# A change to a kernel

A Trainium2 kernel in raw Bass. Each change is traced through the code before it is run; then its result is given, and at the end why.

## The inputs

From the reference program:

~~~python
D_MODEL = 1024
BATCH = 1
SEQ = 512
DEPTH = 1
GRID_W = 64
CTX_LEN = 256
MIX_W = D_MODEL
GDN_W = MIX_W // 2
GDN_DK = 128
GDN_DV = 128
GDN_HEADS = GDN_W // GDN_DV
SSM_W = MIX_W - GDN_W
SSM_HEADDIM = 64
SSM_HEADS = SSM_W // SSM_HEADDIM
SSM_GROUPS = 2
SSM_STATE = 128
SHORT_CONV = 3
CHUNK = 64
D_FF = ((8 * D_MODEL // 3 + 127) // 128) * 128
FFN_CONV = 3
EPS = 1e-6
GDN_SPLITS = (GDN_HEADS * GDN_DK, GDN_HEADS * GDN_DK, GDN_HEADS * GDN_DV, GDN_W, 2 * GDN_HEADS, 2 * GDN_HEADS)
SSM_SPLITS = (SSM_W, SSM_W, SSM_GROUPS * SSM_STATE, SSM_GROUPS * SSM_STATE, 2 * SSM_HEADS)
IN_DIM = sum(GDN_SPLITS) + sum(SSM_SPLITS)
GDN_CONV_CH = 2 * GDN_HEADS * GDN_DK + GDN_HEADS * GDN_DV
SSM_CONV_CH = SSM_W + 2 * SSM_GROUPS * SSM_STATE
DEPTH_2 = 2
Q_BLOCK = 128
N_A = DEPTH_2 // 2
N_B = DEPTH_2 - N_A
ALPHA = (2.0 * DEPTH_2) ** 0.25
BETA = (8.0 * DEPTH_2) ** -0.25
A_HEAD_DIM = 64
A_HEADS = D_MODEL // A_HEAD_DIM
LORA_W = 64
LORA_A = 64
LORA_G = 128
def setup_inputs(seed=0):
    out = dict(first_inputs(seed))
    for name, value in second_inputs(seed + 1).items():
        if name != "x":
            out[name + "_2"] = value
    return out
def setup_inputs(seed=0):
    import zlib
    import numpy as np
    out = dict(_drawn_inputs(seed))
    spreads = {}
    factors = {'ctx': 3.745,
     'c_ctx': 5.155,
     'b_ada': 3.844,
     'norm1_g': 2.746,
     'gdn_norm_g': 6.624,
     'ssm_conv_b': 7.277,
     'ssm_D': 35.432,
     'ssm_norm_g': 4.793,
     'norm2_g': 3.63,
     'ffn_conv_b': 8.0,
     'a_w1_2': 8.0,
     'a_w2_2': 8.0,
     'a_a0_2': 7.003,
     'a_k_k_2': 19.452,
     'a_k_a_2': 5.488,
     'a_lnx_g_2': 5.904,
     'a_lnx_b_2': 8.0,
     'b_subln_g_2': 5.179}
    for name, (base, spread) in spreads.items():
        noise = np.random.default_rng([zlib.crc32(name.encode()), seed]).standard_normal(out[name].shape)
        drawn = base * np.exp(spread * noise) if base else spread * noise
        out[name] = jnp.asarray(drawn.astype(out[name].dtype))
    for name, factor in factors.items():
        out[name] = (out[name] * factor).astype(out[name].dtype)
    return out
~~~

## The kernel

This version passes the check below. Parts that the changes do not touch are left out, as marked.

~~~python
from collections import namedtuple
from contextlib import ExitStack
import numpy as np
import concourse.bass as bass
from concourse import mybir
F32 = mybir.dt.float32
ALU = mybir.AluOpType
ACT = mybir.ActivationFunctionType
AX = mybir.AxisListType
def named(**items):
    return namedtuple("Named", list(items))(**items)
class Program:
# ... lines 13 to 15 left out
P = 128
D = 1024
KD = D // P
SEQ = 512
CTX = 256
TOK = SEQ + CTX
NCX = CTX // P
NC = TOK // P
# ... lines 24 to 36 left out
RING = 3
SLOT = 4096
VECS = [("norm1_g", 8), ("norm2_g", 8), ("final_g", 8), ("b_ada", 48), ("gdn_cw", 36), ("ssm_cw", 24),
# ... lines 40 to 46 left out
    at, out = 0, {}
# ... lines 48 to 53 left out
def const_matrices():
    p, f = np.arange(P)[:, None], np.arange(P)[None, :]
    spread = np.concatenate([np.broadcast_to(p == 32 * q, (P, P)) for q in range(4)], 1)
# ... lines 57 to 66 left out
def bucket_onehot():
# ... lines 68 to 70 left out
                 * np.float32(8)).astype(np.int32)
    b = np.where(rel > 0, 16, 0) + np.where(n < 8, n, np.minimum(large, 15))
# ... lines 73 to 83 stand in the diff
    order += [(part, i) for i in range(4) for part in ("down_a", "down_b")]
    order += [(w, i) for w in ("w_r", "w_k") for i in range(2)] + [("lora", 0)] + [("w_v", i) for i in range(2)]
    order += [("w_o", i) for i in range(2)]
# ... lines 87 to 91 left out
def build(nc, t, out):
    g = Program(nc, t, out)
    with ExitStack() as ctx:
        def sb(name, n):
            return ctx.enter_context(nc.sbuf_tensor(name, [P, n], F32))
        def sem(name):
            return ctx.enter_context(nc.semaphore(name))
        ring = sb("weight_ring", RING * SLOT)
        g.slots = [ring[:, i * SLOT:(i + 1) * SLOT] for i in range(RING)]
# ... lines 101 to 106 stand in the diff
        g.c = named(**{k: consts[:, a:a + n] for k, (a, n) in CONST_AT.items()})
        g.v = named(**{k: vecs[:, a:a + n] for k, (a, n) in VEC_AT.items()})
        g.consts, g.vecs = consts, vecs
        g.landed = [sem(f"weights_landed{i}") for i in range(RING)]
        g.acc_ready = sem("acc_ready")
        g.acc_free = sem("acc_free")
        g.ada_ready = sem("ada_ready")
        g.mod_staged = sem("mod_staged")
        g.mod_turned = sem("mod_turned")
        g.stored = sem("output_stored")
        g.groups = 0
        g.order = weight_order()
        g.release, groups, adas = [], 0, 0
# ... lines 120 to 127 left out
        g.used = 0
        for stage in STAGES:
            stage(g)
def view(g, at, *shape):
    n = int(np.prod(shape))
    v = g.arena[:, at:at + n]
    assert at + n <= 35712, (at, n)
    if len(shape) == 2:
        v = v.rearrange("p (a b) -> p a b", b=shape[1])
    if len(shape) == 3:
        v = v.rearrange("p (a b c) -> p a b c", b=shape[1], c=shape[2])
    return v
def stage_sems(g, ctx, *names):
    g.stage_no += 1
    sems = {n: ctx.enter_context(g.nc.semaphore(f"{n}_{g.stage_no}")) for n in names}
    def clear():
        for x in sems.values():
            g.nc.gpsimd.sem_clear(x)
    ctx.callback(clear)
    return named(**sems)
def stream_weights(g, sp, chunks, ahead=RING):
    end = min(g.used + chunks + ahead, len(g.order))
    for n in range(g.loaded, end):
        if n >= RING:
            sp.wait_ge(*g.release[n - RING])
        name, i = g.order[n]
        src = g.t[name][i]
        sp.dma_start(g.slots[n % RING][:, 0:src.shape[1]], src).then_inc(g.landed[n % RING], 16)
    g.loaded = end
# ... lines 157 to 164 left out
        for off, rhs, width in parts:
# ... lines 166 to 174 left out
def bcast(ap, axis, shape):
    return ap.unsqueeze(axis).to_broadcast(shape)
def group_sums(pe, banks, left, rows):
    for c in range(NC):
        mm = pe.matmul(banks[c // 4][32 * (c % 4):32 * (c % 4) + 32, 0:P], left[0],
                       rows[:, c * P:(c + 1) * P], start=left[1], stop=left[2], skip_group_check=True)
    return mm
# ... lines 182 to 188 stand in the diff
        sq = view(g, 12288, 3, TOK)
# ... lines 190 to 196 stand in the diff
        with nc.Block() as block:
# ... lines 198 to 240 stand in the diff
                act.wait_ge(s.var, 2)
                act.activation(inv[:, 0:P], inv[:, 0:P], ACT.Sqrt).then_inc(s.root, 1)
                act.activation(inv[0:64, P:2 * P], inv[0:64, P:2 * P], ACT.Sqrt).then_inc(s.root, 1)
            @block.vector
            def _(dve):
                dve.memset(cs[:, :, :], 0.0).then_inc(s.padded, 1)
                dve.wait_ge(s.sums, KD)
                parts = (inv[:, 0:P], inv[0:64, P:2 * P])
                for part, sums in zip(parts, (g.banks[0][:, 0:P], g.banks[3][0:64, 0:P])):
                    dve.tensor_scalar(part, sums, 1.0 / D, EPS, ALU.mult, ALU.add).then_inc(s.var, 1)
                for i, part in enumerate(parts):
                    dve.wait_ge(s.root, i + 1)
# ... lines 253 to 277 stand in the diff
    bank = g.banks[7]
    cols = slice((i % 4) * P, (i % 4 + 1) * P)
    for k in range(KD):
        for j in range(4):
# ... lines 282 to 295 stand in the diff
class Chain:
# ... lines 297 to 310 left out
def stage_in_proj(g):
    nc = g.nc
    tiles = []
    for name, n, both, at in (("k", 4, 1, 4), ("v", 4, 1, 8), ("q", 4, 0, 0)):
        tiles += [(name, i, both, g.v.gdn_cw, 12, at + i, None) for i in range(n)]
    for name, n, both, at in (("xs", 4, 1, 0), ("B", 2, 1, 4), ("C", 2, 0, 6)):
# ... lines 317 to 320 left out
    dst = {n: view(g, AT[n], k, w) for n, k, w in (("k", 4, TOK), ("v", 4, TOK), ("q", 4, SEQ), ("xs", 4, TOK),
# ... lines 322 to 328 stand in the diff
    raw = view(g, RAW_AT, NC, 32)
    raw_rows = view(g, 26368, 2, P)
    k, q, v, xs, B = (dst[n] for n in ("k", "q", "v", "xs", "B"))
    tok = [(view(g, AT["v_tok"], NC, 512), v, 4), (view(g, AT["xs_tok"], NC, 512), xs, 4),
           (view(g, AT["B_tok"], NC, 256), B, 2), (view(g, AT["k_tok"], NC, 512), k, 4)]
    jobs = [(*tok[i], c) for i, cs_ in ((0, range(6)), (1, range(4)), (2, range(6)), (3, range(3)), (1, (4, 5)), (3, (3, 4, 5)))
# ... lines 335 to 344 left out
    rows = [(k, sqk, i, NC, 6 * i) for i in range(4)] + [(q, sqq, i, 4, 24 + 4 * i) for i in range(4)]
    bd = [g.c.bd[:, i * P:(i + 1) * P] for i in range(4)]
# ... lines 347 to 352 left out
        first, end, at = batches[b]
        return b, (n - first) % 4, at[:, (n - first) // 4 * P:(n - first) // 4 * P + P]
# ... lines 355 to 386 stand in the diff
                def small_turned():
                    pe.wait_ge(s.rows_out, 2)
                    pe.transpose(g.banks[6][:, 256:384], raw_rows[:, 0, :], g.c.ident)
                    pe.transpose(g.banks[6][:, 384:448], raw_rows[0:64, 1, :], g.c.ident[0:64, 0:64]).then_inc(s.small_ready, 1)
# ... lines 391 to 403 left out
                def turn(j):
                    to, src, n, c = jobs[j]
# ... lines 406 to 417 left out
                def spread(i):
                    src, sq, m, n, at = rows[i]
# ... lines 420 to 422 left out
                    if 1 <= i <= 4:
                        pe.wait_ge(s.unit, i)
                    if i > 4:
                        pe.wait_ge(s.unit, max(4, i - 1))
                    for c in range(n):
                        cols = slice(spread_at(i) + c * P, spread_at(i) + (c + 1) * P)
                        b, j, norm = norm_of(at + c)
                        mm = pe.matmul(g.psum[:, cols], g.c.spread[:, j * P:(j + 1) * P], norm, start=True, stop=True)
                    mm.then_inc(s.spread, 1)
# ... lines 432 to 447 stand in the diff
                    pe.wait_ge(s.unit, 8)
                    for r, h_ in enumerate(halves):
                        pe.matmul(g.banks[5 + r][:, 0:48].rearrange("p (c n) -> p c n", c=NC), g.c.ones[h_, :],
                                  g_decay[h_, :, :], start=True, stop=True).then_inc(s.cum, 1)
# ... lines 452 to 467 stand in the diff
                            norm_sums(1)
# ... lines 469 to 473 left out
                        if (i, m) == (5, 2):
# ... lines 475 to 477 left out
                            spread(2)
                        if (i, m) == (5, 3):
# ... lines 480 to 488 stand in the diff
                            turns(16, 19)
                        if (i, m) == (6, 2):
                            turns(19, 23)
# ... lines 492 to 505 stand in the diff
                        spread(6)
                        spread(7)
                        turns(10, 13)
# ... lines 509 to 514 stand in the diff
                                       scale=gain[:, k_, side:side + 1]).then_inc(s.h_done, 1)
                def silu_of(i):
                    name, m, both = tiles[i][0:3]
                    act.wait_ge(s.conv_done, i + 1)
                    width = TOK if both else SEQ
                    act.activation(dst[name][:, m, :], acc[:, i % 3, 0:width], ACT.Silu).then_inc(s.silu_done, 1)
                def small_rows():
                    act.wait_ge(s.small_rows, 1)
                    act.activation(raw_rows[:, 0, :], g.banks[6][:, 0:P], ACT.Copy).then_inc(s.rows_out, 1)
# ... lines 524 to 537 left out
                def squares(first):
                    for i in range(first, first + 4):
                        src, sq, m, n, at = rows[i]
# ... lines 541 to 546 left out
                def copy_turned(first, end):
                    for j in range(first, end):
                        to, src, n, c = jobs[j]
                        act.wait_ge(s.turned, j + 1)
                        if j == 0:
                            act.wait_ge(s.silu_done, n_conv)
                        if j == 6:
                            act.wait_ge(s.sums, 3)
                        act.activation(to[:, c, :], g.banks[1 + 2 * (j % 2)][:, 0:n * P], ACT.Copy).then_inc(s.copied, 1)
                def gate_exponentials():
# ... lines 557 to 567 stand in the diff
                    if i >= 3:
                        act.wait_ge(s.silu_done, i - 2)
                    for off, lo, width in sides(both):
                        bias = g.v.ssm_cb[:, cb:cb + 1] if cb is not None else 0.0
                        act.activation(acc[:, i % 3, lo:lo + width], g.banks[2 * ((group0 + i) % 3) + off][:, 0:width],
                                       ACT.Identity, bias=bias,
                                       scale=cw[:, step + at:step + at + 1]).then_inc(s.centre, 1)
                    if i >= 1:
# ... lines 576 to 582 stand in the diff
                    if i == 13:
                        squares(0)
# ... lines 585 to 588 left out
                for i in range(n_conv, len(tiles)):
                    name, m = tiles[i][0:2]
                    act.wait_ge(g.acc_ready, group0 + i + 1)
# ... lines 592 to 607 left out
                act.wait_ge(s.cum_exp, 7)
            @block.vector
            def _(dve):
                def small_gates():
                    dve.wait_ge(s.small_out, 1)
                    dve.tensor_tensor(z[:, :, 0:24], raw[:, :, 0:24], bcast(g.v.dt_bias, 1, [P, NC, 24]),
                                      ALU.add).then_inc(s.small_v, 1)
                    dve.tensor_copy(z[:, :, 24:32], raw[:, :, 24:32]).then_inc(s.small_v, 1)
# ... lines 616 to 622 stand in the diff
                    dve.wait_ge(s.small_v, 4)
                    dve.scalar_tensor_tensor(decay[:, :, :], sp_[:, :, 0:24], -1.0, bcast(neg_a, 1, [P, NC, 24]),
# ... lines 625 to 647 left out
                def unit(i):
                    src, sq, m, n, at = rows[i]
                    dve.wait_ge(s.spread, i + 1)
                    dve.tensor_tensor(src[:, m, :], src[:, m, :], g.psum[:, spread_at(i):spread_at(i) + n * P],
                                      ALU.mult).then_inc(s.unit, 1)
                def take_turned(j):
                    to, src, n, c = jobs[j]
                    dve.wait_ge(s.turned, j + 1)
                    if j == 10:
# ... lines 657 to 671 stand in the diff
                        small_gates()
# ... lines 673 to 676 left out
                    dve.wait_ge(s.centre, centres)
                    for tap in (0, 2):
                        for j, (off, lo, width) in enumerate(parts):
# ... lines 680 to 690 left out
                            else:
                                ins.then_inc(s.tap, 1)
                        if tap == 0:
                            dve.wait_ge(s.tap, taps)
                    dve.wait_ge(s.conv_done, i + 1)
                    dve.engine_nop().then_inc(g.acc_free, 1)
                    if i >= 18:
                        take_sums(i - 18)
# ... lines 699 to 723 stand in the diff
def turned_halves(ap, lvl, which):
    m = 1 << lvl
    step, first = (256 + m, 0) if which == 0 else (256 - m, m)
# ... lines 727 to 757 left out
def stage_mixers(g):
# ... lines 759 to 761 left out
    B, C = view(g, AT["B"], 2, TOK), view(g, AT["C"], 2, SEQ)
# ... lines 763 to 771 left out
    t, xs = view(g, 8192, 8, 64), view(g, 8704, 8, 64)
# ... lines 773 to 776 left out
    S = [r0[:, 1024 + 1024 * i:2048 + 1024 * i].rearrange("p (b n) -> p b n", b=8) for i in (0, 1)]
# ... lines 778 to 809 left out
    with ExitStack() as ctx:
# ... lines 811 to 813 left out
        with nc.Block() as block:
            @block.sync
            def _(sp):
                pass
            @block.gpsimd
            def _(pool):
# ... lines 820 to 883 left out
                def decayed_state(i, step):
# ... lines 885 to 887 left out
                    for d, r in sides(step):
                        rows = slice(4 * d, 4 * d + 4)
# ... lines 890 to 1333 left out
        mm = pe.matmul(bank[32 * j:32 * j + 32, 0:P], g.c.ones[:, 0:32], rows[:, i * P:(i + 1) * P],
                       start=first, stop=last, skip_group_check=True)
# ... lines 1336 to 1338 left out
    for _ in range(2):
# ... lines 1340 to 1342 left out
    for _ in range(2):
# ... lines 1344 to 1359 left out
def stage_out_proj(g):
# ... lines 1361 to 1367 left out
    chunk0, group0 = g.used, g.groups
    ks = (4, 5, 6, 7, 0, 1, 2, 3)
    turn_bank = (1, 3, 1, 3, 5, 1, 3, 5)
    with ExitStack() as ctx:
        s = stage_sems(g, ctx, "x_in", "turned", "taken", "sq", "sums", "var", "root", "inv", "spread", "head_sq", "scaled", "mix",
                       "sq2", "power", "gains")
        with nc.Block() as block:
            @block.sync
            def _(sp):
                sp.dma_start(x[:, :, :], g.t["xc"][:, :, CTX:TOK]).then_inc(s.x_in, 16)
                stream_weights(g, sp, 2)
            @block.tensor
            def _(pe):
                def turn(i):
                    src = y_tok if i < 4 else o_tok
# ... lines 1383 to 1432 left out
            def _(act):
                def head_squares(c):
                    for h in range(4):
                        act.activation(junk[:, 4 * c + h, :], o_tok[:, c, h * P:(h + 1) * P], ACT.Square,
                                       accum_out=power_h[:, 4 * c + h:4 * c + h + 1]).then_inc(s.head_sq, 1)
                head_squares(0)
                for i in range(4):
                    act.wait_ge(s.taken, i + 1)
                    if i >= 2:
                        act.wait_ge(s.sums, i - 1)
                    act.activation(sq[:, i % 2, :], gated[:, i, :], ACT.Square).then_inc(s.sq, 1)
                for c in (1, 2, 3):
                    head_squares(c)
                act.wait_ge(s.var, 1)
                act.activation(inv, inv, ACT.Sqrt).then_inc(s.root, 1)
                act.wait_ge(s.var, 2)
                act.activation(inv_h, inv_h, ACT.Sqrt).then_inc(s.root, 1)
                for k in range(KD):
                    act.wait_ge(g.acc_free, group0 + k + 1)
                    if k >= 3:
                        act.wait_ge(s.power, k - 2)
                    act.activation(sq2[:, k % 2, :] if k else power, x[:, k, :], ACT.Square).then_inc(s.sq2, 1)
# ... lines 1455 to 1505 left out
        mm = pe.matmul(bank[:, j * P:(j + 1) * P], g.c.spread[:, j * P:(j + 1) * P], rows, start=True, stop=True)
# ... lines 1507 to 1520 left out
    lo, hi = slice(0, half), slice(half, SEQ)
# ... lines 1522 to 1532 left out
    chunk0, group0 = g.used, g.groups
# ... lines 1534 to 1555 left out
        s = stage_sems(g, ctx, "sums", "side", "side4", "prod", "p1", "took", "centre", "tap", "conv", "silu", "hid", "order",
                       "added", "sq", "power", *RMS_SEMS)
# ... lines 1558 to 1567 left out
            def _(sp):
                stream_weights(g, sp, ALL)
# ... lines 1570 to 1845 left out
R_AT, K_AT, V_AT = 0, 4096, 8192
# ... lines 1847 to 1850 left out
    at = [12288 + 512 * k for k in range(KD)]
    at[4], at[6], at[7] = BONUS_AT + 1024, BONUS_AT + 1536, BONUS_AT + 3072
# ... lines 1853 to 1864 left out
    chunk0, group0 = g.used, g.groups
# ... lines 1866 to 1884 left out
            def _(sp):
                sp.dma_start(lora2, g.t["lora2"]).then_inc(s.lora_in, 16)
                stream_weights(g, sp, 6)
                sp.wait_ge(s.lora_in, 16)
# ... lines 1889 to 2131 left out
    rs, ks, vs = (view(g, at, KD, SEQ) for at in (R_AT, K_AT, V_AT))
# ... lines 2133 to 2145 left out
    t, xs = view(g, 20480, 8, 64), view(g, 20992, 8, 64)
# ... lines 2147 to 2149 left out
    psum = g.psum
# ... lines 2151 to 2159 left out
        both = psum[:, :].rearrange("p (b n) -> p b n", b=8)[:, first:first + step + 1:step, :]
# ... lines 2161 to 2184 left out
            def _(sp):
                stream_weights(g, sp, 0)
# ... lines 2187 to 2630 left out
                def unit(p):
                    y = y_of(p).rearrange("p t d n -> p (t d) n")
                    dve.wait_ge(s.root, p + 1)
                    dve.reciprocal(yvar, yvar).then_inc(s.rinv, 1)
                    dve.wait_ge(s.rinv, p + 1)
                    dve.tensor_tensor(y, y, bcast(yvar, 2, [P, 8, 64]), ALU.mult).then_inc(s.hat, 1)
# ... lines 2637 to 2672 left out
                def scaled(p):
                    dve.wait_ge(s.exp, 4 * p + 4)
                    dve.tensor_tensor(by_chunk(at_)[:, :, 1:64], by_chunk(at_)[:, :, 1:64], by_chunk(e_t)[:, :, 0:63],
                                      ALU.mult).then_inc(s.prep, 1)
                    dve.tensor_tensor(by_chunk(at_)[:, :, 0], by_chunk(at_)[:, :, 0], back, ALU.mult).then_inc(s.prep, 1)
                    dve.tensor_tensor(rs[:, p, :], rs[:, p, :], e_t, ALU.mult).then_inc(s.prep, 1)
                    dve.tensor_tensor(fstep[:, p, 0:7], by_chunk(e_t)[:, 0:7, 63], emid[:, 1:8],
                                      ALU.mult).then_inc(s.f, 1)
# ... lines 2681 to 2795 left out
    mean, square, _ = norm_stats(g)
# ... lines 2797 to 2803 left out
def residual_product(g, src, begun=(), three=(0, 2, 4)):
    nc = g.nc
    x = view(g, X_AT, KD, SEQ)
    sq, shift, first = view(g, SQUARE_AT, 2, SEQ), view(g, SHIFT_AT, SEQ), view(g, FIRST_AT, P)
    total, power = view(g, TOTAL_AT, SEQ), view(g, TOTAL_AT + SEQ, SEQ)
    chunk0, group0 = g.used, g.groups
    quarters = range(4)
    banks = [g.banks[three[m % 3]] for m in range(KD)]
# ... lines 2812 to 2821 left out
            def _(sp):
                stream_weights(g, sp, 2)
# ... lines 2824 to 2852 left out
            def _(act):
                act.wait_ge(s.shift_all, 1)
                act.activation(shift, g.banks[5][:, :], ACT.Copy).then_inc(s.shift, 1)
                for k in range(KD):
                    tile_ready(act, k)
                    if k >= 3:
                        act.wait_ge(s.power, k - 2)
                    act.activation(sq[:, k % 2, :] if k else power, x[:, k, :], ACT.Square).then_inc(s.sq, 1)
# ... lines 2861 to 2902 left out
    mean, _, inv = norm_stats(g)
# ... lines 2904 to 2906 left out
    for _ in range(2):
# ... lines 2908 to 2917 left out
    _, square, inv = norm_stats(g)
# ... lines 2919 to 2942 left out
    lo, hi = slice(0, HALF), slice(HALF, SEQ)
# ... lines 2944 to 2946 left out
    chunk0, group0 = g.used, g.groups
    UP, ALL = 8, 16
    sq = [view(g, at + HALF, HALF) for at in (MLP_V_AT, 35328 - HALF)] + [g.c.lvl[:, SEQ:SEQ + HALF], view(g, MLP_S1_AT, HALF)]
    first = view(g, 35584, P)
# ... lines 2951 to 2980 left out
            def _(sp):
                stream_weights(g, sp, ALL)
# ... lines 2983 to 3275 left out
Q_AT, PROB_AT, REV_AT, O_AT = 0, 12288, 16384, 28160
LAM_AT = 32256
# ... lines 3278 to 3291 left out
    lo, hi = slice(0, HALF), slice(HALF, SEQ)
    side = [view(g, at, 4, HALF) for at in QKV_SIDE_AT]
    p1, u2, v_ = (view(g, QKV_P1_AT + 512 * n, 2, HALF) for n in range(3))
    chunk0, group0 = g.used, g.groups
# ... lines 3296 to 3313 left out
            def _(sp):
                sp.dma_start(onehot[0:32, :], g.t["onehot"]).then_inc(s.tables, 16)
                sp.dma_start(table[0:32, :], g.t["rel_bias"]).then_inc(s.tables, 16)
                sp.wait_ge(s.line_sb, 2)
                sp.dma_start(rel, line[0:NH, :]).then_inc(s.line_out, 16)
                sp.wait_ge(s.line_out, 16)
                sp.dma_start(rev[:, :, :], windows).then_inc(s.rev, 16)
                stream_weights(g, sp, ALL)
                sp.wait_ge(s.rev, 16)
# ... lines 3323 to 3410 left out
            def _(act):
                head_act(g, act, s, 1)
                act.wait_ge(s.line, 1)
                act.activation(line[0:NH, 0:512], g.banks[6][0:NH, :], ACT.Copy).then_inc(s.line_sb, 1)
                act.activation(line[0:NH, 512:640], g.banks[7][0:NH, 0:128], ACT.Copy).then_inc(s.line_sb, 1)
                for c in range(ALL):
                    act.wait_ge(s.prod, 6 * c + 1)
                    if c >= 1:
                        act.wait_ge(s.took, 6 * (c - 1) + 2)
                    act.activation(p1.rearrange("p a n -> p (a n)"), g.banks[0][:, :], ACT.Copy,
                                   scale=1.0 if c < 4 else SCALE).then_inc(s.p1, 1)
                    if c == 1:
                        act.wait_ge(s.lam, 1)
                        act.activation(lam[:, 0:2], lam[:, 0:2], ACT.Exp).then_inc(s.lam_exp, 1)
# ... lines 3425 to 3488 left out
    turned = [view(g, PROB_AT + 3072 + 512 * b, 4, P) for b in (0, 1)]
    junk = view(g, REV_AT + 4096, P)
    lam, gain = view(g, LAM_AT + 3, 1), view(g, LAM_AT + 4, 1)
# ... lines 3492 to 3504 left out
        s = stage_sems(g, ctx, "gain", "chain", "scores", "top", "max", "exp", "attn", "turned", "copied", "values", "sq",
                       "oev", "var", "root", "rinv", "scaled")
        with nc.Block() as block:
            @block.sync
            def _(sp):
                stream_weights(g, sp, 0)
# ... lines 3511 to 3689 left out
            def _(sp):
                for k in range(KD):
                    sp.wait_ge(s.normed, k + 1)
                    sp.dma_start(g.out[:, k, :], x[:, k, :]).then_inc(g.stored, 16)
                sp.wait_ge(g.stored, 16 * KD)
            @block.tensor
            def _(pe):
                head_pe(g, pe, s)
            @block.scalar
            def _(act):
                head_act(g, act, s, 3)
            @block.vector
            def _(dve):
                head_inverse(g, dve, s)
                head_tiles(g, dve, s, 0, KD)
                dve.wait_ge(s.scaled, KD)
# ... lines 3706 to 3727 left out
    w_in = i["w_in"][0]
# ... lines 3729 to 3731 left out
    zs, xs, bc = w_in[:, 2064:2576], w_in[:, 2576:3088], w_in[:, 3088:3600]
# ... lines 3733 to 3743 left out
    vecs = np.concatenate([vec[n] for n, _ in VECS], 1)
# ... lines 3745 to 3751 left out
        xc=fm(np.concatenate([i["ctx"][0], i["x"][0]], 0)), cc=np.ascontiguousarray(cc.reshape(KD, P, 2).transpose(1, 0, 2)),
        vecs=np.ascontiguousarray(vecs), consts=const_matrices(), onehot=bucket_onehot(),
        rel_bias=np.ascontiguousarray(i["rel_bias_2"]),
        w_small=np.ascontiguousarray(w_in[:, small_cols].reshape(KD, P, 32).transpose(1, 0, 2)),
        ada=tiled(i["w_ada"][0], 512), w_in=tiled(np.concatenate([k, v, q, xs, bc, zg, zs], 1), 512),
# ... lines 3757 to 3776 left out
~~~

## The check

Each version is built for the chip and then run in the instruction-level simulator with its race detector on. The run must end, and the outputs must be finite and agree with the reference within bounds. A version can fail by a data race, a semaphore race, a deadlock, NaN or inf, wrong values, a read of memory that it has not written, or a refusal by the build. The simulator fills memory that was never written with NaN and refuses most reads of bytes that still belong to an earlier tile.

## Change 1, to the kernel above

~~~diff
--- before.py
+++ after.py
@@ -73,11 +73,12 @@
     assert (b[rel <= -P] == 15).all()
     rows = np.arange(32)[:, None]
     return np.ascontiguousarray((rows == b[None, :]).astype(np.float32) - (rows == 15))
-ADAS = ((4,), (5,), (6,), (7,), (8, 9), (10, 11), ())
+LATE_ADAS = ((4,), (5,), (6,), (7,), (8,), (9,), (10, 11))
 def weight_order():
-    order = [("ada", i) for i in range(4)]
-    for i, adas in enumerate(ADAS):
-        order.append(("w_in", i))
+    order = [("ada", 0), ("ada", 2), ("w_in", 0), ("ada", 1), ("ada", 3)]
+    for i, adas in enumerate(LATE_ADAS):
+        if i:
+            order.append(("w_in", i))
         order += [("ada", j) for j in adas]
     order += [("w_out", i) for i in range(2)]
     order += [("gate_up", i) for i in range(DFF // 256)]
@@ -101,6 +102,8 @@
         consts = sb("consts_sb", NCONST)
         vecs = sb("vecs_sb", NVEC)
         g.mod = sb("mod", 96)[:, :].rearrange("p (t c) -> p t c", c=2)
+        g.cond = sb("cond", KD)
+        g.mod_staging = sb("mod_staging", 512)
         g.arena = sb("arena", 35712)
         g.psum = ctx.enter_context(nc.psum_tensor("psum", [P, 4096], F32))
         g.banks = [g.psum[:, 512 * i:512 * (i + 1)] for i in range(8)]
@@ -182,7 +185,7 @@
 def stage_norm1(g):
     nc = g.nc
     with ExitStack() as ctx:
-        s = stage_sems(g, ctx, "cond_in", "x_in", "consts_in", "vecs_in", "small_in", "squares", "c_silu", "padded", "sums",
+        s = stage_sems(g, ctx, "cond_in", "x_in", "x_rest", "consts_in", "vecs_in", "small_in", "squares", "c_silu", "padded", "sums",
                        "var", "root", "inv", "spread", "scaled", "mod_sum", "gain")
         xc = view(g, 6144, KD, TOK)
         h = view(g, 0, KD, TOK)
@@ -190,7 +193,7 @@
         inv = view(g, 12288 + 3 * TOK, 2 * P)
         cv = view(g, 12288 + 4 * TOK, KD, 2)
         cs = view(g, CS_AT, KD, 32)
-        staged = view(g, MOD_ROWS_AT, 512)
+        staged = g.mod_staging
         gain = view(g, GAIN_AT, KD, 2)
         small = view(g, SMALL_AT, KD, 32)
         n_chunk = g.used
@@ -198,43 +201,43 @@
             @block.sync
             def _(sp):
                 sp.dma_start(cv[:, :, :], g.t["cc"]).then_inc(s.cond_in, 16)
-                sp.dma_start(xc[:, :, :], g.t["xc"]).then_inc(s.x_in, 16)
-                stream_weights(g, sp, 1, 0)
+                sp.dma_start(xc[:, 0:4, :], g.t["xc"][:, 0:4, :]).then_inc(s.x_in, 16)
                 sp.dma_start(g.consts[:, 0:FIRST_CONSTS], g.t["consts"][:, 0:FIRST_CONSTS]).then_inc(s.consts_in, 16)
+                sp.dma_start(xc[:, 4:8, :], g.t["xc"][:, 4:8, :]).then_inc(s.x_rest, 16)
+                stream_weights(g, sp, 2, 0)
+                sp.dma_start(g.vecs[:, :], g.t["vecs"]).then_inc(s.vecs_in, 16)
                 stream_weights(g, sp, 3, 0)
-                sp.dma_start(g.vecs[:, :], g.t["vecs"]).then_inc(s.vecs_in, 16)
                 sp.dma_start(small[:, :, :], g.t["w_small"]).then_inc(s.small_in, 16)
-                stream_weights(g, sp, 4)
+                stream_weights(g, sp, 5, 0)
                 sp.wait_ge(s.vecs_in, 16)
                 sp.wait_ge(s.small_in, 16)
             @block.tensor
             def _(pe):
-                pe.wait_ge(s.c_silu, 1)
-                mod_chunk(g, pe, n_chunk, 0, cs)
                 pe.wait_ge(s.consts_in, 16)
                 for k in range(KD):
                     pe.wait_ge(s.squares, k + 1)
                     group_sums(pe, (g.banks[0], g.banks[3]), (g.c.ones[:, 0:32], k == 0, k == KD - 1), sq[:, k % 3, :]).then_inc(s.sums, 1)
-                mod_chunk(g, pe, n_chunk + 1, 1, cs)
+                pe.wait_ge(s.c_silu, 2)
+                mod_chunk(g, pe, n_chunk, 0, cs)
                 pe.wait_ge(s.inv, 2)
                 quarter_spread(pe, g, g.banks[1], inv[:, 0:P])
                 for j in (0, 1):
                     mm = pe.matmul(g.banks[2][:, j * P:(j + 1) * P], g.c.spread[0:64, j * P:(j + 1) * P], inv[0:64, P:2 * P],
                                    start=True, stop=True)
                 mm.then_inc(s.spread, 1)
-                mod_chunk(g, pe, n_chunk + 2, 2, cs)
-                for _ in range(2):
-                    pe.matmul(g.banks[5][:, :], g.c.ident, g.c.spread, start=True, stop=True)
-                mod_chunk(g, pe, n_chunk + 3, 3, cs)
+                mod_chunk(g, pe, n_chunk + 1, 2, cs)
                 pe.wait_ge(g.mod_staged, 1)
-                mod_turn(g, pe, staged, 0)
+                mod_turn(g, pe, staged, 0, (0, 2))
             @block.scalar
             def _(act):
                 act.wait_ge(s.cond_in, 16)
                 act.wait_ge(s.padded, 1)
                 act.activation(cs[:, :, 0:2], cv[:, :, :], ACT.Silu).then_inc(s.c_silu, 1)
+                act.activation(g.cond[:, :], cv[:, :, 0], ACT.Silu).then_inc(s.c_silu, 1)
                 act.wait_ge(s.x_in, 16)
                 for k in range(KD):
+                    if k == 4:
+                        act.wait_ge(s.x_rest, 16)
                     if k >= 3:
                         act.wait_ge(s.sums, k - 2)
                     act.activation(sq[:, k % 3, :], xc[:, k, :], ACT.Square).then_inc(s.squares, 1)
@@ -253,25 +256,34 @@
                     dve.reciprocal(part, part).then_inc(s.inv, 1)
                 dve.wait_ge(s.spread, 1)
                 dve.wait_ge(s.x_in, 16)
-                for k in range(KD):
+                dve.wait_ge(s.x_rest, 16)
+                def scaled(k):
                     dve.tensor_tensor(h[:, k, :], xc[:, k, :], g.psum[:, 512:512 + TOK], ALU.mult).then_inc(s.scaled, 1)
-                dve.wait_ge(g.ada_ready, 4)
-                dve.tensor_copy(staged, g.banks[7][:, :]).then_inc(g.mod_staged, 1)
+                for k in range(6):
+                    scaled(k)
+                dve.wait_ge(g.ada_ready, 2)
+                stage_columns(g, dve, 0).then_inc(g.mod_staged, 1)
+                scaled(6)
                 dve.wait_ge(s.vecs_in, 16)
                 dve.wait_ge(g.mod_turned, 1)
-                dve.tensor_tensor(*mod_rows(g, 0), ALU.add).then_inc(s.mod_sum, 1)
+                dve.tensor_tensor(*mod_rows(g, 0, slice(0, 4, 2)), ALU.add).then_inc(s.mod_sum, 1)
                 dve.wait_ge(s.mod_sum, 1)
-                dve.tensor_scalar(gain[:, :, :], g.mod[:, 8:16, :], 1.0, None, ALU.add).then_inc(s.gain, 1)
-                dve.wait_ge(s.gain, 1)
-                dve.tensor_tensor(gain[:, :, :], gain[:, :, :], bcast(g.v.norm1_g, 2, [P, 8, 2]),
-                                  ALU.mult).then_inc(s.gain, 1)
+                first_gain(g, dve, gain, slice(0, 4), s.gain)
+                scaled(7)
                 dve.wait_ge(s.gain, 2)
                 dve.wait_ge(s.scaled, KD)
         g.h = h
-        g.used += 4
+        g.used += 2
+def stage_columns(g, dve, first):
+    both = [ap[:, :].rearrange("p (i t n) -> p i t n", i=2, t=2)[:, :, first, :] for ap in (g.mod_staging, g.banks[7])]
+    return dve.tensor_copy(*both)
+def first_gain(g, dve, gain, ks, done):
+    part = gain[:, ks, :]
+    dve.tensor_scalar(part, g.mod[:, 8 + ks.start:8 + ks.stop, :], 1.0, None, ALU.add).then_inc(done, 1)
+    dve.wait_ge(done, 1)
+    dve.tensor_tensor(part, part, bcast(g.v.norm1_g[:, ks], 2, [P, 4, 2]), ALU.mult).then_inc(done, 1)
 SMALL_AT = 35712 - 256
 CS_AT = SMALL_AT - 32 * KD
-MOD_ROWS_AT = 32512
 GAIN_AT = 33024
 def mod_chunk(g, pe, n, i, cs):
     w = chunk_at(g, pe, n, KD, 512)
@@ -282,14 +294,17 @@
             mm = pe.matmul(bank[32 * j:32 * j + 32, cols], cs[:, k, :], w[:, k, j * P:(j + 1) * P],
                            start=(k == 0), stop=(k == KD - 1), skip_group_check=True)
     mm.then_inc(g.ada_ready, 1)
-def mod_turn(g, pe, staged, part):
-    for i in range(4):
-        mm = pe.transpose(g.banks[6][:, i * P:(i + 1) * P], staged[:, i * P:(i + 1) * P], g.c.ident)
+def mod_bank(g, part):
+    return g.banks[7 if part == 2 else 6]
+def mod_turn(g, pe, staged, part, blocks=range(4)):
+    for i in blocks:
+        mm = pe.transpose(mod_bank(g, part)[:, i * P:(i + 1) * P], staged[:, i * P:(i + 1) * P], g.c.ident)
     mm.then_inc(g.mod_turned, 1)
-def mod_rows(g, part):
-    out = g.mod[:, 16 * part:16 * part + 16, :].rearrange("p (i j) c -> p i j c", j=4)
-    turned = g.banks[6][:, :].rearrange("p (i j r) -> p i j r", i=4, j=4)[:, :, :, 0:2]
-    bias = bcast(g.v.b_ada[:, 16 * part:16 * part + 16].rearrange("p (i j) -> p i j", j=4), 3, [P, 4, 4, 2])
+def mod_rows(g, part, blocks=slice(0, 4)):
+    n = len(range(4)[blocks])
+    out = g.mod[:, 16 * part:16 * part + 16, :].rearrange("p (i j) c -> p i j c", j=4)[:, blocks]
+    turned = mod_bank(g, part)[:, :].rearrange("p (i j r) -> p i j r", i=4, j=4)[:, blocks, :, 0:2]
+    bias = bcast(g.v.b_ada[:, 16 * part:16 * part + 16].rearrange("p (i j) -> p i j", j=4)[:, blocks], 3, [P, n, 4, 2])
     return out, turned, bias
 AT = dict(v=6144, xs=9216, k=12288, q=15360, zg=17408, zs=19456, B=21504, C=23040,
           v_tok=24064, k_tok=27136, xs_tok=30208, B_tok=33280)
@@ -322,7 +337,7 @@
                                                   ("B", 2, TOK), ("C", 2, SEQ), ("zg", 4, SEQ), ("zs", 4, SEQ))}
     h = view(g, 0, KD, TOK)
     cs = view(g, CS_AT, KD, 32)
-    staged = view(g, MOD_ROWS_AT, 512)
+    staged = g.mod_staging
     gain = view(g, GAIN_AT, KD, 2)
     small = view(g, SMALL_AT, KD, 32)
     acc = view(g, 24064, 3, TOK)
@@ -355,32 +370,72 @@
     def spread_at(i):
         return 5 * 512 if i < 4 else (5 + i % 2) * 512
     with ExitStack() as ctx:
-        s = stage_sems(g, ctx, "consts_late", "h_done", "small_rows", "rows_out", "small_ready", "small_out", "centre", "tap", "conv_done",
+        s = stage_sems(g, ctx, "consts_late", "mod_sum", "gain", "weighed", "h_done", "small_rows", "rows_out", "small_ready", "small_out", "centre", "tap", "conv_done",
                        "silu_done", "mod_done", "sq", "sums", "var", "root", "inv", "spread", "unit", "turned", "copied",
                        "taken", "small_v", "small_a", "gates", "cum", "cum_exp", "tails")
         chunk0, group0 = g.used, g.groups
+        def w_in_at(i):
+            return chunk0 + (2 + 2 * i if i else 0)
+        def late_ada(j):
+            return chunk0 + (16 if j == 11 else 2 * j - 5)
         with nc.Block() as block:
             @block.sync
             def _(sp):
+                stream_weights(g, sp, 5, 0)
                 sp.dma_start(g.consts[:, FIRST_CONSTS:NCONST], g.t["consts"][:, FIRST_CONSTS:NCONST]).then_inc(s.consts_late, 16)
-                stream_weights(g, sp, 15, 1)
+                stream_weights(g, sp, 17, 1)
                 sp.wait_ge(s.consts_late, 16)
+            @block.gpsimd
+            def _(pool):
+                for j in range(4, 12):
+                    c, done = late_ada(j), 10 * (j - 4)
+                    w = g.slots[c % RING][:, :].rearrange("p (k n) -> p k n", k=KD)
+                    pool.wait_ge(g.landed[c % RING], 16 * (c // RING + 1))
+                    for k_ in range(KD):
+                        pool.tensor_scalar(w[:, k_, :], w[:, k_, :], g.cond[:, k_:k_ + 1], None, ALU.mult).then_inc(s.weighed, 1)
+                    pool.wait_ge(s.weighed, done + 8)
+                    pool.tensor_tensor(w[:, 0:4, :], w[:, 0:4, :], w[:, 4:8, :], ALU.add).then_inc(s.weighed, 1)
+                    pool.wait_ge(s.weighed, done + 9)
+                    pool.tensor_tensor(w[:, 0:2, :], w[:, 0:2, :], w[:, 2:4, :], ALU.add).then_inc(s.weighed, 1)
             @block.tensor
             def _(pe):
+                def first_products(w):
+                    for k_ in range(KD):
+                        pe.wait_ge(s.h_done, 2 * (k_ + 1))
+                        for i in range(3):
+                            for off, lo, width in ((0, CTX, SEQ), (1, 0, CTX)):
+                                mm = pe.matmul(g.banks[2 * ((group0 + i) % 3) + off][:, 0:width], w[:, k_, i * P:(i + 1) * P],
+                                               h[:, k_, lo:lo + width], start=(k_ == 0), stop=(k_ == KD - 1))
+                            if k_ == KD - 1:
+                                mm.then_inc(g.acc_ready, 1)
+                        if k_ == 1:
+                            mod_chunk(g, pe, chunk0 + 1, 1, cs)
+                        if k_ == 2:
+                            mod_chunk(g, pe, chunk0 + 2, 3, cs)
+                            pe.wait_ge(g.mod_staged, 2)
+                            mod_turn(g, pe, staged, 0, (1, 3))
+                def late_sums(j):
+                    if j == 8:
+                        pe.wait_ge(g.mod_staged, 3)
+                    pe.wait_ge(s.weighed, 10 * (j - 3))
+                    w = g.slots[late_ada(j) % RING][:, 0:1024].rearrange("p (k n) -> p k n", k=2)
+                    cols = slice((j % 4) * P, (j % 4 + 1) * P)
+                    for k_ in (0, 1):
+                        for q_ in range(4):
+                            mm = pe.matmul(g.banks[7][32 * q_:32 * q_ + 32, cols], g.c.ones[:, 0:32], w[:, k_, q_ * P:(q_ + 1) * P],
+                                           start=(k_ == 0), stop=(k_ == 1), skip_group_check=True)
+                    mm.then_inc(g.ada_ready, 1)
                 def product(n, w, i):
                     group = group0 + i
                     if i >= 3:
                         pe.wait_ge(g.acc_free, group - 2)
                     for off, lo, width in ((0, CTX, SEQ), (1, 0, CTX))[:1 + tiles[i][2]]:
                         for k_ in range(KD):
-                            if i == 0 and off == 0:
-                                if k_ == 0:
-                                    pe.matmul(g.banks[5][:, :], g.c.ident, g.c.spread, start=True, stop=True)
-                                pe.wait_ge(s.h_done, 2 * (k_ + 1))
                             mm = pe.matmul(g.banks[2 * (group % 3) + off][:, 0:width], w[:, k_, (i % 4) * P:(i % 4 + 1) * P],
                                            h[:, k_, lo:lo + width], start=(k_ == 0), stop=(k_ == KD - 1))
                     mm.then_inc(g.acc_ready, 1)
                 def small_products():
+                    pe.wait_ge(s.mod_sum, 1)
                     for k_ in range(KD):
                         mm = group_sums(pe, (g.banks[6], g.banks[7]), (small[:, k_, :], k_ == 0, k_ == KD - 1), h[:, k_, :])
                     mm.then_inc(s.small_rows, 1)
@@ -432,36 +487,39 @@
                 def gate_sums():
                     pe.wait_ge(s.consts_late, 16)
                     pe.wait_ge(s.gates, 3)
-                    pe.wait_ge(g.mod_staged, 3)
+                    pe.wait_ge(s.unit, 8)
                     for part, tris in enumerate(((g.c.le, g.c.ge), (g.c.gt, g.c.lt), (g.c.ones, g.c.ones))):
                         for d in (0, 1):
                             at = 64 + 96 * part + 48 * d
-                            pe.matmul(g.banks[7][:, at:at + 48].rearrange("p (c n) -> p c n", c=NC), tris[d],
+                            pe.matmul(g.banks[6][:, at:at + 48].rearrange("p (c n) -> p c n", c=NC), tris[d],
                                       decay[:, :, 12 * d + 4:12 * d + 12], start=True, stop=True)
                     for part in (0, 1):
                         for d in (0, 1):
                             at = 352 + 48 * part + 24 * d
-                            mm = pe.matmul(g.banks[7][:, at:at + 24].rearrange("p (c n) -> p c n", c=NC), bd[2 * part + d],
+                            mm = pe.matmul(g.banks[6][:, at:at + 24].rearrange("p (c n) -> p c n", c=NC), bd[2 * part + d],
                                            g_decay[:, :, 4 * d:4 * d + 4], start=True, stop=True)
                     mm.then_inc(s.cum, 1)
                 def gate_totals():
                     pe.wait_ge(s.unit, 8)
+                    pe.wait_ge(s.cum_exp, 5)
                     for r, h_ in enumerate(halves):
                         pe.matmul(g.banks[5 + r][:, 0:48].rearrange("p (c n) -> p c n", c=NC), g.c.ones[h_, :],
                                   g_decay[h_, :, :], start=True, stop=True).then_inc(s.cum, 1)
                 def turns(first, end):
                     for j in range(first, end):
                         turn(j)
-                n = chunk0
                 for i in range(7):
+                    n = w_in_at(i)
                     w = chunk_at(g, pe, n, KD, 512)
-                    n += 1
-                    for m in range(4):
+                    if i == 0:
+                        first_products(w)
+                        small_products()
+                    for m in range(0 if i else 3, 4):
                         product(n, w, 4 * i + m)
-                        if (i, m) == (0, 1):
-                            small_products()
-                        if (i, m) == (0, 2):
+                        if i == 0:
                             small_turned()
+                        elif m == 1:
+                            late_sums(3 + i)
                         if (i, m) == (4, 2):
                             norm_sums(0)
                         if (i, m) == (4, 3):
@@ -480,9 +538,7 @@
                             spread(3)
                             spread(4)
                         if (i, m) == (6, 0):
-                            pe.wait_ge(g.mod_staged, 3)
                             pe.wait_ge(s.unit, 8)
-                            mod_turn(g, pe, staged, 2)
                             turns(13, 16)
                         if (i, m) == (6, 1):
                             gate_sums()
@@ -492,14 +548,14 @@
                         if (i, m) == (6, 3):
                             gate_totals()
                             turns(23, len(jobs))
-                    for j in ADAS[i]:
-                        if j == 8:
-                            pe.wait_ge(s.small_out, 1)
-                            pe.wait_ge(g.mod_staged, 2)
-                            mod_turn(g, pe, staged, 1)
-                        mod_chunk(g, pe, n, j, cs)
-                        n += 1
+                            late_sums(10)
+                            late_sums(11)
+                            pe.wait_ge(g.mod_staged, 4)
+                            mod_turn(g, pe, staged, 2)
                     if i == 4:
+                        pe.wait_ge(s.small_out, 1)
+                        pe.wait_ge(g.mod_staged, 3)
+                        mod_turn(g, pe, staged, 1)
                         norm_sums(2)
                     if i == 5:
                         spread(5)
@@ -509,6 +565,8 @@
             @block.scalar
             def _(act):
                 for k_ in range(KD):
+                    if k_ == 4:
+                        act.wait_ge(s.gain, 2)
                     for side, lo, hi in ((1, 0, CTX), (0, CTX, TOK)):
                         act.activation(h[:, k_, lo:hi], h[:, k_, lo:hi], ACT.Identity,
                                        bias=g.mod[:, k_, side:side + 1],
@@ -557,11 +615,11 @@
                     act.wait_ge(s.cum, 1)
                     for out, at in ((e_cum, 64), (dte, 160), (e_tot, 256)):
                         act.activation(out.rearrange("p c (d n) -> p d c n", d=2),
-                                       g.banks[7][:, at:at + 96].rearrange("p (d c n) -> p d c n", d=2, c=NC),
+                                       g.banks[6][:, at:at + 96].rearrange("p (d c n) -> p d c n", d=2, c=NC),
                                        ACT.Exp).then_inc(s.cum_exp, 1)
                     for out, at in ((g_cum, 352), (g_tail, 400)):
                         act.activation(out.rearrange("p c (d n) -> p d c n", d=2),
-                                       g.banks[7][:, at:at + 48].rearrange("p (d c n) -> p d c n", d=2, c=NC),
+                                       g.banks[6][:, at:at + 48].rearrange("p (d c n) -> p d c n", d=2, c=NC),
                                        ACT.Exp).then_inc(s.cum_exp, 1)
                 for i, (name, m, both, cw, step, at, cb) in enumerate(tiles[:n_conv]):
                     act.wait_ge(g.acc_ready, group0 + i + 1)
@@ -576,7 +634,7 @@
                         silu_of(i - 1)
                     if i == 1:
                         small_rows()
-                    if i == 2:
+                    if i == 3:
                         small_tokens()
                     if i == 5:
                         softplus()
@@ -616,7 +674,7 @@
                     dve.wait_ge(s.small_v, 2)
                     dve.tensor_scalar(pos[:, :, 0:24], z[:, :, 0:24], 0.0, None, ALU.max).then_inc(s.small_v, 1)
                 def decays():
-                    dve.wait_ge(g.ada_ready, 12)
+                    dve.wait_ge(g.ada_ready, 4)
                     dve.wait_ge(s.small_a, 4)
                     dve.wait_ge(s.small_v, 3)
                     dve.tensor_tensor(sp_[:, :, 0:24], sp_[:, :, 0:24], pos[:, :, 0:24], ALU.add).then_inc(s.small_v, 1)
@@ -657,15 +715,19 @@
                         dve.wait_ge(s.spread, 8)
                         dve.wait_ge(s.small_v, 8)
                         dve.wait_ge(s.gates, 3)
-                    if src is xs:
-                        dve.wait_ge(g.mod_turned, 3)
                     dve.tensor_copy(to[:, c, :], g.banks[1 + 2 * (j % 2)][:, 0:n * P]).then_inc(s.taken, 1)
                 def stage_modulation(done):
                     dve.wait_ge(g.ada_ready, done)
-                    dve.tensor_copy(staged, g.banks[7][:, :]).then_inc(g.mod_staged, 1)
+                    dve.tensor_copy(staged[:, :], g.banks[7][:, :]).then_inc(g.mod_staged, 1)
                 def add_modulation(part):
-                    dve.wait_ge(g.mod_turned, part + 1)
+                    dve.wait_ge(g.mod_turned, part + 2)
                     dve.tensor_tensor(*mod_rows(g, part), ALU.add).then_inc(s.mod_done, 1)
+                dve.wait_ge(g.ada_ready, 4)
+                stage_columns(g, dve, 1).then_inc(g.mod_staged, 1)
+                dve.wait_ge(g.mod_turned, 2)
+                dve.tensor_tensor(*mod_rows(g, 0, slice(1, 4, 2)), ALU.add).then_inc(s.mod_sum, 1)
+                dve.wait_ge(s.mod_sum, 1)
+                first_gain(g, dve, gain, slice(4, 8), s.gain)
                 centres = taps = 0
                 for i, (name, m, both, cw, step, at, cb) in enumerate(tiles[:n_conv]):
                     if i == 4:
@@ -699,25 +761,21 @@
                 take_sums(2)
                 add_modulation(1)
                 inverse_norms()
-                for i in range(5):
-                    unit(i)
-                stage_modulation(12)
-                for i in range(5, len(rows)):
+                for i in range(len(rows)):
                     unit(i)
                 decays()
-                for j in range(10, 13):
+                for j in range(10, len(jobs)):
                     take_turned(j)
-                add_modulation(2)
-                for j in range(13, len(jobs)):
-                    take_turned(j)
+                stage_modulation(12)
                 dve.wait_ge(s.cum_exp, 5)
                 dve.wait_ge(s.small_v, 8)
                 dve.tensor_tensor(dte[:, :, :], dte[:, :, :], dt[:, :, :], ALU.mult).then_inc(s.tails, 1)
                 dve.tensor_tensor(g_tail[:, :, :], g_tail[:, :, :], g_beta[:, :, :], ALU.mult).then_inc(s.tails, 1)
                 dve.wait_ge(s.tails, 2)
+                add_modulation(2)
                 dve.wait_ge(s.taken, len(jobs) - 10)
                 dve.wait_ge(s.mod_done, 2)
-        g.used += 15
+        g.used += 17
         g.groups += 28
 def half_blocks(ap, lvl, which):
     return ap.rearrange("p (x t m) -> p x t m", t=2, m=1 << lvl)[:, :, which, :]
~~~

### Trace

1. Hunks in order.
- `weight_order`: ada0, ada2, w_in0, ada1, ada3, ada4, then w_in1..6 each followed by late adas.
- New SBUF tensors `g.cond` [P,8] and `g.mod_staging` [P,512].
- `stage_norm1`: semaphore `x_rest`, split `xc` load, only ada0 and ada2 consumed, `mod_turn` on blocks (0,2), `stage_columns`, `first_gain`, `g.used += 2`.
- `mod_bank`: part 2 turns into bank 7, the others into bank 6.
- `stage_in_proj`: semaphores `mod_sum`, `gain`, `weighed`; `w_in_at`, `late_ada`; a gpsimd block; `first_products`, `late_sums`; `small_products` waits `mod_sum`.
- `gate_sums` and `gate_exponentials` move from bank 7 to bank 6; `gate_totals` waits `cum_exp` 5.
- PE loop, ACT wait on `s.gain`, `small_tokens` at i == 3, DVE prologue and tail, `g.used += 17`.

2. Chunk indices. Order: 0 ada0, 1 ada2, 2 w_in0, 3 ada1, 4 ada3, 5 ada4, 6 w1, 7 ada5, 8 w2, 9 ada6, 10 w3, 11 ada7, 12 w4, 13 ada8, 14 w5, 15 ada9, 16 w6, 17 ada10, 18 ada11. With chunk0 = 2, `w_in_at` gives 2, 6, 8, ..., 16. `late_ada` gives 4→5, 5→7, 9→15, 10→17, 11→18. All match, and 2 + 17 = 19 chunks as before (4 + 15).

3. Slot release in norm1. `stream_weights(g, sp, 5, 0)` loads chunks 3 and 4, waiting on `release[0]` and `release[1]`, the consumers of ada0 and ada2, both in this stage. Chunk 5 waits on `release[2]` for w_in0 and is issued in `stage_in_proj`. The table is built in lines 120 to 127, left out, and it is not changed by the diff. If it counts `ada_ready` by arrival order, the increments arrive as ada0, ada2, ada1, ada3, ada4..., which is the stream order.

4. Can the ring deadlock? `first_products` holds slot 2 (chunk 2) and consumes chunks 3 and 4 from slots 0 and 1, already issued. Chunk 5 goes to slot 2 after product 3. `late_sums(4)` runs at i = 1, m = 1 and needs chunk 5, weighed by the pool; chunk 6 waits for ada1. At the end `late_sums(9)` at (6,1) frees chunk 15, which lets chunk 18 load, and `late_sums(11)` comes at (6,3). Chunk 17 waits for w4, long finished. No cycle appears here.

5. Norm1 data. The `xc` halves have one semaphore each; ACT waits `x_rest` at k == 4, DVE waits for both. `c_silu` reaches 2 from two ACT instructions, and PE waits for 2. `mod_chunk` with i = 0 and 2 fills bank 7 columns 0:128 and 256:384. `stage_columns(g, dve, 0)` views 512 as (2,2,128) and takes t = 0, the same columns, after `ada_ready` 2. `mod_rows(g, 0, slice(0, 4, 2))` writes mod rows 0:4 and 8:12, and `first_gain` reads 8:12 after `mod_sum` 1. Shifts 0:4 and gains 0:4 exist for ACT's k_ 0..3.

6. In-proj prologue. PE waits `h_done` 2, 4, runs ada1, waits 6, runs ada3 (`ada_ready` 4). DVE stages columns t = 1 (`mod_staged` 2), PE turns blocks (1,3) (`mod_turned` 2), DVE writes rows 4:8 and 12:16, then gains 4:8. ACT at k_ == 4 waits `s.gain` 2, and PE's wait for `h_done` 10 follows the turn. The products occupy banks 0 to 5, the modulation 6 and 7, so no open group loses its bits.

7. `small_products` writes banks 6 and 7 after `s.mod_sum` 1. That increment follows DVE's read of bank 6, and transitively the staging read of bank 7 through `mod_staged` 2 and `mod_turned` 2. The hazard is closed by that chain.

8. `late_sums(4)` writes bank 7, columns 0:128, all quadrants. The second `rows_out` read of bank 7 precedes it, since `small_turned` waits `s.rows_out` 2 at i = 0. Is the move of `small_tokens` needed? `small_turned` now follows product 3; ACT at i == 3 has waited `acc_ready` group0+4. `small_rows` at i == 1 needs only `small_products`. Product 3 waits `acc_free` 1, which needs ACT's i = 0 centre and DVE's taps after it, so PE advances.

9. Pool arithmetic. Each j adds 8 + 1 + 1 = 10 to `weighed`; PE waits `10 * (j - 3)`: 10 for j = 4, 80 for j = 11. The first add waits done+8, the second done+9, so each pool read follows completion of its writer. All operands are SBUF, in accordance with the GPSIMD having no PSUM port. `g.cond` is written in norm1. The ones-matmul sums 128 partitions over two halves, giving silu(c)·W in all 32 rows of quadrant q. After the turn both r = 0 and r = 1 hold the latent value; for parts 1 and 2 the context column changes, and any readers of it are left out. The slot is refilled only after PE's `ada_ready`, which follows the pool's last write.

10. PSUM flags in `late_sums`. At k_ = 0 each quadrant gets one `start=True`, at k_ = 1 one accumulate. The Trainium skill, "PSUM — Partial Sum Buffer", says a first matmul clears bits, not data, over bank and written quadrants, so earlier column blocks keep their values. Between j = 4 and 7 does another writer touch bank 7? The bodies of `norm_sums` are left out; `norm_sums(0)` first runs at (4,2), after `late_sums(7)` at (4,1) and possibly beside `stage_modulation(8)`, whose call stands in lines 673 to 676 or 699 onward, partly left out.

11. Spreads. `spread_at(i)` for i < 4 is column 2560 with 768 columns: banks 5 and 6, not 7. So ada8 at (5,1) in bank 7 survives them. `late_sums(8)` waits `mod_staged` 3, the staging of ada4..7. `mod_turn` part 1 writes bank 6 after `small_out` 1 and `mod_staged` 3. DVE runs `add_modulation(1)` (`mod_turned` 3) before `inverse_norms`, which the spreads depend on through left-out waits.

12. Bank 6 at the end. `gate_sums` waits `unit` 8, the last DVE read of spread(7) in bank 6. `gate_totals` writes bank 6 columns 0:48 after `cum_exp` 5, so ACT's five reads are complete. Do products touch bank 6? They use 2·(group%3)+off ≤ 5.

13. `decays` now waits `ada_ready` 4 rather than 12, which removes a cycle: `gate_sums` at (6,1) needs `gates` 3 before `late_sums(11)`. The dropped `mod_turned` wait in `take_turned` guarded `staged` at 32512 inside xs_tok; `staged` now has its own tensor.

14. Part 2. `stage_modulation(12)` waits `ada_ready` 12 and overwrites `staged`; PE's earlier read of it finished at `mod_turned` 3, which DVE awaited. PE waits `mod_staged` 4 and transposes into bank 7 after DVE's read; `add_modulation(2)` waits `mod_turned` 4. All `turns` precede `late_sums(10)` on PE, so DVE's `take_turned` loop can finish before `stage_modulation(12)`.

15. Space. Ring 49152 B + arena 142848 B + mod 384 B + new 2080 B = 194464 B, before consts and vecs, whose sizes are left out; the total cannot be formed.

16. Weighing. No printed line yields a certain fault. Open risks are the release table, the SBUF total and the left-out norm sums. The riskiest new access is the pool's in-place rewrite of a ring slot, closed by the `landed` wait, `pe.wait_ge(s.weighed, 10 * (j - 3))` and the `ada_ready` release. The forecast is a pass, with moderate confidence.

Verdict before the run: it passes the check (chance of passing: 62 in 100).

### Result

The version passed the check. It also gave the right result on a Trainium2 chip.

## Why change 1 passed

A near version failed with a data race:

~~~text
PsumBankConflict: PSUM bank conflict (core 0): PE WRITE(psum) and the earlier Activation READ(psum) both use PSUM bank 6, partitions 0-31, and nothing orders them: the earlier instruction is Activation instruction #122 and engine PE is only synchronized with Activation instructions through #116.
Prior Instruction I-1452 : ACT Activation out=[dt.float32@arena_set+35488:[[35712, 128], [4, 2], [8, 6], [1, 4]]] in=[dt.float32@psum_set+3472:[[4096, 128], [1, 48]], 0, 1, 0] func=ActivationFunctionType.Exp  update:S[cum_exp_2]++1
[cut]
~~~

From that version to this one:

~~~diff
--- before.py
+++ after.py
@@ -502,4 +502,5 @@
                 def gate_totals():
                     pe.wait_ge(s.unit, 8)
+                    pe.wait_ge(s.cum_exp, 5)
                     for r, h_ in enumerate(halves):
                         pe.matmul(g.banks[5 + r][:, 0:48].rearrange("p (c n) -> p c n", c=NC), g.c.ones[h_, :],
~~~

The easiest place to break is PSUM bank 6 at the end of `stage_in_proj`. The change moves `gate_sums` and `gate_exponentials` from bank 7 to bank 6, where `gate_totals` already writes `g.banks[5 + r][:, 0:48]` for r = 1. In the kernel above ACT read bank 7, so the two never met. `pe.wait_ge(s.unit, 8)` orders PE behind DVE, not behind ACT's `Exp` reads of bank 6. The added `pe.wait_ge(s.cum_exp, 5)` holds PE until all 3 + 2 `Exp` reads are complete.

The near version lacks that line. The message names the reader: I-1452 reads `psum_set+3472`, and 3472 = 6 × 512 + 400, the `(g_tail, 400)` exponential, the fifth increment of `cum_exp`. The PE writer is cut from the message; it is likely the r = 1 matmul of `gate_totals`, since that wait alone differs.

The columns are disjoint: 0:48 is written and 64:448 is read. The rule comes from the Trainium skill, "PSUM — Partial Sum Buffer": two engines on one bank and quadrant at once collide even at different addresses, with an error status and mostly wrong reads. The message applies that bank and quadrant rule to two accesses that nothing orders. The near version on a chip: not run.

The trace in hindsight. Step 12 decided it: it found `gate_totals` writing bank 6 behind `cum_exp` 5 and counted five ACT reads. It omitted that the columns are disjoint and the bank rule forces the wait. Step 16 ranked the gpsimd rewrite of ring slots riskiest; the near run failed at bank 6 instead.

Step 4 has one false clause: chunk 17 waits on `release[14]`, and by step 2's own list chunk 14 is w5, not w4. The conclusion stands, because w5's last product is at (5,3), before `late_sums(10)` at (6,3).

Steps 3, 4 and 9 rested on the left-out release table, step 9 also on whether unseen lines read the context column, steps 10 and 11 on left-out `norm_sums` and spread waits, step 15 on unseen sizes. The pass settles these for the check: SBUF fits, the ring does not deadlock, bank 7 shows no conflict, values agree. The chip run gave the right result.

To carry over. When a change moves a PSUM result to another bank, list every other engine's access to that bank in the same quadrant and find what orders each pair, such as a completion wait, even where the columns are disjoint. Count the readers' increments so that the wait value covers the last read.
